# A change to a kernel

A Trainium2 kernel in Tile for eight cores. Each change is traced through the code before it is run; then its result is given, and at the end why.

## The inputs

From the reference program:

~~~python
D_MODEL = 1024
BATCH = 1
SEQ = 512
DEPTH = 1
ATTN_HEADS = 8
HEAD_DIM = 64
ATTN_WIDTH = ATTN_HEADS * HEAD_DIM
MOBA_BLOCK = 256
MOBA_TOPK = 3
MOBA_QCHUNK = 128
REL_BUCKETS = 32
REL_MAX_DISTANCE = 2048
GMLP_WIDTH = D_MODEL // 2
GMLP_GROUPS = 8
GMLP_GROUP_DIM = GMLP_WIDTH // GMLP_GROUPS
GMLP_CHUNK = 128
PEER_HEADS = 8
PEER_NKEYS = 128
PEER_EXPERTS = PEER_NKEYS * PEER_NKEYS
PEER_QDIM = 128
PEER_HALF = PEER_QDIM // 2
PEER_TOPK = 16
PEER_TOKCHUNK = 128
IN_WIDTH = 3 * ATTN_WIDTH + 2 * GMLP_WIDTH + 2 * D_MODEL
NORM_EPS = 1e-6
NEG_INF = -1e30
kernel_name = "hybrid_moba_gmlp_peer_block"
_drawn_inputs = setup_float32
def setup_float32(seed: int = 0) -> dict:
    key = jax.random.key(0)
    ks = jax.random.split(key, 24)
    f32 = jnp.float32
    L = DEPTH
    def nrm(k, shape, scale):
        return jax.random.normal(k, shape, f32) * scale
    return {
        "x": nrm(ks[0], (BATCH, SEQ, D_MODEL), 1.0),
        "c": nrm(ks[1], (BATCH, D_MODEL), 1.0),
        "ada_w": nrm(ks[2], (L, D_MODEL, 6 * D_MODEL), 0.5 * D_MODEL ** -0.5),
        "ada_b": nrm(ks[3], (L, 6 * D_MODEL), 0.02),
        "pre_g1": 1.0 + nrm(ks[4], (L, D_MODEL), 0.02),
        "post_g1": 1.0 + nrm(ks[5], (L, D_MODEL), 0.02),
        "w_in": nrm(ks[6], (L, D_MODEL, IN_WIDTH), D_MODEL ** -0.5),
        "gmlp_ln_g": 1.0 + nrm(ks[7], (L, GMLP_WIDTH), 0.02),
        "gmlp_ln_b": nrm(ks[8], (L, GMLP_WIDTH), 0.02),
        "gmlp_w_s": nrm(ks[9], (L, GMLP_GROUPS, GMLP_CHUNK, GMLP_CHUNK), GMLP_CHUNK ** -0.5),
        "gmlp_b_s": 1.0 + nrm(ks[10], (L, GMLP_GROUPS, GMLP_CHUNK), 0.02),
        "rel_bias": nrm(ks[11], (REL_BUCKETS, ATTN_HEADS), 0.5),
        "w_branch_attn": nrm(ks[12], (L, ATTN_WIDTH, D_MODEL), ATTN_WIDTH ** -0.5),
        "w_branch_gmlp": nrm(ks[13], (L, GMLP_WIDTH, D_MODEL), GMLP_WIDTH ** -0.5),
        "w_out": nrm(ks[14], (L, D_MODEL, D_MODEL), D_MODEL ** -0.5),
        "pre_g2": 1.0 + nrm(ks[15], (L, D_MODEL), 0.02),
        "post_g2": 1.0 + nrm(ks[16], (L, D_MODEL), 0.02),
        "peer_w_query": nrm(ks[17], (L, D_MODEL, PEER_HEADS * PEER_QDIM), D_MODEL ** -0.5),
        "peer_sub_keys": nrm(ks[18], (L, 2, PEER_NKEYS, PEER_HALF), PEER_HALF ** -0.5),
        "peer_u": nrm(ks[19], (L, PEER_EXPERTS, D_MODEL), D_MODEL ** -0.5),
        "peer_v": nrm(ks[20], (L, PEER_EXPERTS, D_MODEL), D_MODEL ** -0.5),
    }
def setup_float32(seed=0):
    import zlib
    import numpy as np
    out = dict(_drawn_inputs(seed))
    spreads = {}
    factors = {'gmlp_ln_g': 3.466, 'gmlp_ln_b': 3.648, 'gmlp_b_s': 2.87, 'post_g2': 8.0}
    for name, (base, spread) in spreads.items():
        noise = np.random.default_rng([zlib.crc32(name.encode()), seed]).standard_normal(out[name].shape)
        drawn = base * np.exp(spread * noise) if base else spread * noise
        out[name] = jnp.asarray(drawn.astype(out[name].dtype))
    for name, factor in factors.items():
        out[name] = (out[name] * factor).astype(out[name].dtype)
    return out
def setup_inputs():
    return {k: jnp.asarray(v).astype(jnp.bfloat16) for k, v in setup_float32(0).items()}
~~~

## The kernel

This version passes the check below. Parts that the changes do not touch are left out, as marked.

~~~python
import numpy as np
import ml_dtypes
from concourse import mybir
import concourse.bass as bass
BF = mybir.dt.bfloat16
F16 = mybir.dt.float16
F32 = mybir.dt.float32
I32 = mybir.dt.int32
AF = mybir.ActivationFunctionType
OP = mybir.AluOpType
AX = mybir.AxisListType
E8 = ("core_a", "core_b", "hbm")
GRP = [list(range(8))]
EPS = 1e-6
BREAKS = list(range(17)) + [22, 30, 40, 54, 73, 99, 134, 182, 246, 332, 450]
CANDS = ((0, 1, 16), (1, 1, 8), (2, 2, 5), (4, 4, 3), (8, 8, 1))
def input_shard_spec():
    return {
        "x": (None, E8, None),
        "c": (None, E8),
        "ada_w": (None, E8, None),
        "rel_bias": (None, E8),
        "gmlp_ln_g": (None, E8),
        "gmlp_ln_b": (None, E8),
        "gmlp_w_s": (None, E8, None, None),
        "gmlp_b_s": (None, E8, None),
        "peer_u": (None, E8, None),
        "peer_v": (None, E8, None),
    }
def _consts():
    bf = ml_dtypes.bfloat16
    ident = np.eye(128)
    flip = np.eye(128)[::-1]
    triu = np.triu(np.ones((128, 128)))
    stk = np.concatenate([np.eye(64), np.eye(64)], 0)
    iota = np.tile(np.arange(128)[None], (128, 1))
    oneh = np.zeros((128, 640))
    for n in range(640):
        rel = 511 - n
        if rel < 0:
            oneh[32, n] = -1e30
        else:
            b = max(i for i, s in enumerate(BREAKS) if s <= rel)
            oneh[b, n] = 1.0
    c1 = np.ascontiguousarray(ident).astype(bf)
    c2 = np.concatenate([flip, triu, stk, iota, oneh], 1).astype(bf)
    kidx = np.tile(np.arange(128)[None], (128, 1))
    code = np.tile(np.arange(54)[None], (128, 1))
    ci = np.concatenate([kidx, code], 1).astype(np.int32)
    blk = np.kron(np.eye(16), np.ones((8, 8))).astype(np.float32)
    return c1, c2, ci, blk
def kernel(tc, ins, outs):
    nc = tc.nc
    V, A, P, T, S = nc.vector, nc.scalar, nc.gpsimd, nc.tensor, nc.sync
    c1, c2, ci, cb = _consts()
    d1 = nc.inline_tensor(c1, "cst1")
    d2 = nc.inline_tensor(c2, "cst2")
    d3 = nc.inline_tensor(ci, "cst3")
    d4 = nc.inline_tensor(cb, "cst4")
    with tc.sbuf_pool(name="sb", bufs=1) as sb, tc.psum_pool(name="ps", bufs=8) as ps, \
            tc.sbuf_pool(name="t4", bufs=3) as p4, tc.sbuf_pool(name="t8", bufs=2) as p8, \
            tc.sbuf_pool(name="u8", bufs=4) as pu:
        ET = mybir.EngineType
        with tc.manual_schedule():
            _n = [0]
            def bank(dt=F32):
                _n[0] += 1
                return ps.tile([128, 512 if dt == F32 else 1024], dt, tag="bk", name=f"bk{_n[0]}")
            def tl(shape, dt, name, tag=None):
                if tag:
                    return sb.tile(shape, dt, name=name, tag=tag)
                return sb.tile(shape, dt, name=name)
            def t4(name, dt=F32, shape=(128, 1024)):
                return p4.tile(list(shape), dt, name=name, tag="t4")
            def exch(dst, src, name, gates=(), **kw):
                with tc.collective(replica_groups=GRP, shared_outs=[dst], sems=1, stream=name) as cc:
                    cc.remote_dma_broadcast_einops(dst, src, remote_sem=cc.sems[0], **kw)
                    for gd, gsrc in gates:
                        P.tensor_copy(gd, gsrc)
                    cc.wait_inc(cc.sems[0], 16, acquire=[dst])
            HEADX = dict(rearrange="R (p a) S f -> S (R p) a f", sizes={"a": 4, "p": 16})
            A2A = dict(rearrange="R p S f -> S p R f")
            AG = dict(repeat="R p f -> S p R f")
            AGT = dict(repeat="R p a t -> S p a (R t)")
            cT = tl([128, 1], BF, "cT")
            ident = tl([128, 128], BF, "ident")
            va = tl([56, 128], BF, "va")
            vb = tl([24, 128], BF, "vb")
            def rows(n):
                return ins[n].rearrange("o (a p) -> (o a) p", p=128)
            ada1 = t4("ada1", BF, (128, 2048))
            xo = tl([64, 1024], BF, "xo", "xo")
            A.dma_start(out=cT[:], in_=ins["c"].rearrange("o p -> p o"))
            for hf in range(2):
                S.dma_start(out=ada1[:, 1024 * hf:1024 * hf + 1024], in_=ins["ada_w"][0][:, 1024 * hf:1024 * hf + 1024])
            S.dma_start(out=xo[:], in_=ins["x"][0])
            S.dma_start(out=ident[:], in_=d1[:, :])
            A.preload_act_table_set("exp_and_others")
            S.dma_start(out=va[8:56, :], in_=rows("ada_b"))
# ... lines 100 to 102 left out
            wi = tl([128, 8, 576], BF, "wi", "wi")
            w_in = ins["w_in"][0]
            cst = tl([128, 1088], BF, "cst")
            S.dma_start(out=cst[:], in_=d2[:, :])
            ws = tl([128, 128], BF, "ws")
            bs = tl([1, 128], BF, "bs")
            S.dma_start(out=bs[:], in_=ins["gmlp_b_s"][0, 0:1, :])
            pid = nc.sync.partition_id()
            def ldwi(c0, o0, n):
                S.dma_start(out=wi[:, :, o0:o0 + n], in_=w_in[:, bass.ds(pid * n + c0, n)].rearrange("(a p) n -> p a n", p=128))
            for s in (2, 4, 0, 1):
                ldwi(512 * s, 64 * s, 64)
            lb = tl([1, 64], BF, "lb")
            S.dma_start(out=lb[:], in_=ins["gmlp_ln_b"][0:1, :])
            lgb = tl([128, 64], BF, "lgb")
            skd = tl([128, 2, 64], BF, "skd")
            ksti = tl([128, 182], I32, "ksti")
            blk = tl([128, 128], F32, "blk")
            kidx, code = ksti[:, 0:128], ksti[:, 128:182]
            flip, triu, stk = cst[:, 0:128], cst[:, 128:256], cst[:, 256:320]
            iota, oneh = cst[:, 320:448], cst[0:33, 448:1088]
            ones = tl([128, 128], BF, "ones")
            V.memset(ones[:], 1.0)
            epsc = tl([128, 1], F32, "epsc")
            V.memset(epsc[:], EPS)
            nhalf = tl([128, 8], F32, "nhalf")
            V.memset(nhalf[:], -0.5)
            qbd = tl([128, 8, 2, 128], F16, "qbd")
            P.memset(qbd[:], 0.0)
            bd = tl([128, 3, 128], BF, "bd")
            P.memset(bd[:], 0.0)
            def bc8(x):
                return x.unsqueeze(2).to_broadcast([128, 8, 64])
            def v3(x):
                return x.rearrange("p (a t) -> p a t", a=8)
            def sumsq(sq):
                pr_ = bank()
                for kt in range(8):
                    T.matmul(pr_[:, 0:64], ones[:], sq[:, kt, :], start=kt == 0, stop=kt == 7)
                return pr_[:, 0:64]
            def rsq(ms, name):
                ln = tl([128, 64], F32, name + "ln", "lnt")
                A.activation(ln[:], ms, AF.Ln, bias=epsc[:, 0:1], scale=1.0 / 1024)
                r = tl([128, 64], F32, name + "r")
                A.activation(r[:], ln[:], AF.Exp, scale=-0.5)
                return r[:].unsqueeze(1).to_broadcast([128, 8, 64])
            def modmm(w, cts):
                pm = bank()
                for k, ct in enumerate(cts):
                    T.matmul(pm[:, 2 * k:2 * k + 2], w[:, 128 * ct:128 * ct + 128], chl[:], start=True, stop=True)
                return pm
            def modout(pm, nct, name):
                mo = tl([128, nct], F32, name + "o")
                V.tensor_reduce(mo[:], pm[:, 0:2 * nct].rearrange("p (c t) -> p c t", t=2), AX.X, OP.add)
                return mo, None if name == "mdb" else tl([128, 8, nct], F32, name + "g")
            def modin(mod, mg, vsl):
                V.tensor_reduce(mod, mg[:].rearrange("p r c -> p c r"), AX.X, OP.add)
                V.tensor_tensor(mod, mod, vsl, OP.add)
            th = tl([128, 1], F32, "th")
            A.activation(th[:], cT[:], AF.Tanh, scale=0.5)
            A.preload_act_table_set("natural_log_exp_and_others")
            A.dma_start(out=rb[0:32, :], in_=ins["rel_bias"][:, :])
            A.dma_start(out=ws[:], in_=ins["gmlp_w_s"][0, 0])
            cnd = tl([128, 1], F32, "cnd")
            V.scalar_tensor_tensor(cnd[:], th[:], 1.0, cT[:], OP.add, OP.mult)
            chl = tl([128, 2], F16, "chl")
            V.tensor_scalar(chl[:, 0:1], cnd[:], 0.5, None, OP.mult)
# ... lines 170 to 177 left out
            hT = p8.tile([128, 8, 512], F16, name="hT", tag="t8")
# ... lines 179 to 196 left out
            def warm(n):
                pwm = bank()
                for _ in range(n):
                    T.matmul(pwm[:], ones[:], cst[:, 0:512], start=True, stop=True)
# ... lines 201 to 213 left out
            scr = nc.dram_tensor("lscr", [1, 640], BF)
# ... lines 215 to 241 left out
            ada2 = p8.tile([128, 4096], BF, name="ada2", tag="t8")
            us = [pu.tile([128, 4, 1024], BF, name=f"u{i}", tag="u8") for i in range(4)]
            def ldwb(i):
                S.dma_start(out=wb[i][:], in_=ins[("w_branch_attn", "w_branch_gmlp")[i]][0].rearrange("(q a) n -> q a n", a=4))
            def ldw(w, n, i0, i1):
                S.dma_start(out=w[:, i0:i1], in_=ins[n][0, 128 * i0:128 * i1, :].rearrange("(a p) n -> p a n", p=128))
            def ldwq(i):
                S.dma_start(out=wq[i][:], in_=ins["peer_w_query"][0, 512 * i:512 * i + 512, :].rearrange("(a p) n -> p a n", p=128))
            def ldu(i):
                if i == 0:
                    S.dma_start(out=us[i][:], in_=ins["peer_u"][0, 512 * i:512 * i + 512, :].rearrange("(a p) d -> p a d", p=128))
                    return
                for b in range(4):
                    S.dma_start(out=us[i][32 * b:32 * b + 32].rearrange("e a (g c) -> e (a g) c", g=4),
                                in_=ins["peer_u"][0, 512 * i:512 * i + 512, 256 * b:256 * b + 256].rearrange("(g e) c -> e g c", e=32))
            def lduh(i, h):
                S.dma_start(out=us[i][:, 2 * h:2 * h + 2],
                            in_=ins["peer_u"][0, 512 * i:512 * i + 512, :].rearrange("(a p) d -> p a d", p=128)[:, 2 * h:2 * h + 2])
            def ldwbh(i, h):
                S.dma_start(out=wb[i][:, 2 * h:2 * h + 2],
                            in_=ins[("w_branch_attn", "w_branch_gmlp")[i]][0].rearrange("(q a) n -> q a n", a=4)[:, 2 * h:2 * h + 2])
# ... lines 263 to 266 left out
            for hf in range(2):
                ycc.wait_inc(ycc.sems[7 + hf], 16, acquire=[hT[:, 4 * hf:4 * hf + 4]])
            S.dma_start(out=eb[:], in_=bass.AP(tensor=scr[0:1, :].tensor, offset=0, ap=[[1, 128], [1, 512]]))
            ldwi(512 * 3, 64 * 3, 64)
# ... lines 271 to 303 left out
            P.tensor_copy(wb[0][0:1, 0, 0:1], st[0:1, 0, 0:1])
            ycc.wait_inc(ycc.sems[6], 16, acquire=[stg[:]])
            ldwb(0)
            def ldada(c0, c1):
                S.dma_start(out=ada2[:, c0:c1], in_=ins["ada_w"][0][:, 2048 + c0:2048 + c1])
            ldada(0, 3072)
# ... lines 310 to 323 left out
            def zumm(k0, k1):
                for kt in range(k0, k1):
                    T.matmul(pzu[0:64, :], wi[:, kt, 192:256], hT[:, kt, :], start=kt == 0, stop=kt == 7)
# ... lines 327 to 331 left out
            def scores(i):
                n = 128 * (i + 1)
                pS = pSs[i] = bank()
                T.matmul(pS[:, 0:n], flip, eb[:, 384 - 128 * i:512], start=True, stop=False)
                T.matmul(pS[:, 0:n], qT[:, 128 * i:128 * i + 128], kT[:, 0:n], start=False, stop=True)
            gts = t4("gts", F32, (128, 8, 2, 64))
            pgs = [None, None]
            def gmm(s, k0, k1):
                if k0 == 0:
                    pgs[s] = bank()
                for kt in range(k0, k1):
                    T.matmul(pgs[s][:], wi[:, kt, 320 + 128 * s:448 + 128 * s], hT[:, kt, :], start=kt == 0, stop=kt == 7)
            def gact(s):
                A.activation(gts[:, :, s, :], pgs[s][:].rearrange("p (r t) -> p r t", r=8), AF.Tanh, scale=0.5)
            def smax(i):
                n = 128 * (i + 1)
                V.tensor_reduce(nm[:, i:i + 1], pSs[i][:, 0:n], AX.X, OP.max, negate=True)
                pe = pes[i] = tl([128, 512], F16, f"pe{i}", f"pe{i}")
                A.activation(pe[:, 0:n], pSs[i][:, 0:n], AF.Exp, bias=nm[:, i:i + 1], accum_out=zz[:, i:i + 1])
            ptps, ptss = {}, {}
            def pscale(i):
                n = 128 * (i + 1)
                V.reciprocal(rz[:, i:i + 1], zz[:, i:i + 1])
                V.tensor_scalar(pes[i][:, 0:n], pes[i][:, 0:n], rz[:, i:i + 1], None, OP.mult)
            def ptr(i):
                pt = ptps[i] = bank(F16)
                for j in range(i + 1):
                    T.transpose(pt[:, 128 * j:128 * j + 128], pes[i][:, 128 * j:128 * j + 128], ident16[:])
            def ptev(i):
                n = 128 * (i + 1)
                pts = ptss[i] = tl([128, 512], F16, f"pts{i}", f"pts{i % 2}")
                V.tensor_copy(pts[:, 0:n], ptps[i][:, 0:n])
            def pvm(i):
                for j in range(i + 1):
                    T.matmul(pya[0:64, 128 * i:128 * i + 128], vsb[:, j, :], ptss[i][:, 128 * j:128 * j + 128],
                             start=j == 0, stop=j == i)
# ... lines 368 to 375 left out
            rv = tl([128, 4], F32, "rv")
            vn = tl([128, 4, 64], F16, "vn")
            smax(3)
            smax(2)
            V.tensor_reduce(sm[:], stg[:].rearrange("p r f -> p f r"), AX.X, OP.add)
            smax(1)
            V.tensor_scalar(mu[:], sm[:, 0:4], 1.0 / 512, None, OP.mult)
            smax(0)
            V.tensor_tensor(mu2[:], mu[:], mu[:], OP.mult)
            pscale(3)
            V.scalar_tensor_tensor(var[:], sm[:, 4:8], 1.0 / 512, mu2[:], OP.mult, OP.subtract)
            pscale(2)
            V.tensor_scalar(var[:], var[:], EPS, None, OP.add)
            P.tensor_tensor(gz2[:], gz[:], mu[:].unsqueeze(2).to_broadcast([128, 4, 64]), OP.subtract)
            P.tensor_tensor(gz2[:], gz2[:], lgb[:].unsqueeze(1).to_broadcast([128, 4, 64]), OP.mult)
            P.tensor_tensor(rv[:], var[:], nhalf[:, 0:4], OP.pow)
            P.tensor_tensor(vn[:], gz2[:], rv[:].unsqueeze(2).to_broadcast([128, 4, 64]), OP.mult)
            A.preload_act_table_set("gelu_apprx_tanh_and_others")
            gu = tl([64, 512], F32, "gu", "gu")
            A.activation(gu[:], pzu[0:64, :], AF.Gelu_apprx_tanh)
            ptr(3)
            pscale(1)
            ptr(2)
            pscale(0)
            gmm(0, 2, 4)
            ptr(1)
            ptr(0)
            pya = bank()
            ptev(3)
            pvm(3)
# ... lines 406 to 411 left out
            for i in range(4):
                T.matmul(pmx[0:64, 128 * i:128 * i + 128], vn[:, i, :], wsT[:], start=False, stop=i == 3)
            gmm(0, 4, 8)
            yas = tl([64, 8, 2, 64], F16, "yas", "hl")
            pya3 = pya[0:64, :].rearrange("p (r t) -> p r t", r=8)
            yg = tl([64, 512], F32, "yg", "f21")
            ygs = tl([64, 8, 2, 64], F16, "ygs", "ygs")
            yg3 = yg[:].rearrange("p (r t) -> p r t", r=8)
            A.copy(yas[:, :, 0, :], pya3)
            V.tensor_tensor(yas[:, :, 1, :], pya3, yas[:, :, 0, :], OP.subtract)
            V.tensor_tensor(yg[:], pmx[0:64, :], gu[:], OP.mult)
            A.copy(ygs[:, :, 0, :], yg3)
            gact(0)
            V.tensor_tensor(ygs[:, :, 1, :], yg3, ygs[:, :, 0, :], OP.subtract)
            gmm(1, 0, 8)
            gact(1)
            pvb = bank(BF)
            T.transpose(pvb[:, 0:24], vb[:], ident[0:24, 0:24])
            vt2 = tl([128, 24], F32, "vt2")
            V.tensor_copy(vt2[:], pvb[:, 0:24])
            pm2 = modmm(ada2, range(24))
            mo2, _ = modout(pm2, 24, "mdb")
            yex = [(ydst[0], yas[:].rearrange("p r s t -> p r (s t)"), HEADX), (ydst[1], ygs[:].rearrange("p r s t -> p r (s t)"), HEADX),
                   *[(ydst[2 + s], gts[:, :, s, :], A2A) for s in range(2)], (mg2[:], mo2[:], AG)]
            for k, (d_, s_, kw) in enumerate(yex):
                if k == 1:
                    P.tensor_copy(wo[0:1, 3, 0:1], yas[0:1, 0, 1, 0:1])
                    ldw(wo, "w_out", 3, 5)
                ycc.remote_dma_broadcast_einops(d_, s_, remote_sem=ycc.sems[k], **kw)
            P.tensor_copy(wo[0:1, 5, 0:1], mo2[0:1, 0:1])
            for k, (d_, _, _) in enumerate(yex):
                ycc.wait_inc(ycc.sems[k], 16, acquire=[d_])
            ldw(wo, "w_out", 5, 8)
            ldu(0)
# ... lines 446 to 450 left out
            us_ = [tl([128, 8, 64], F32, f"mu_{bi}", f"f2{bi}") for bi in range(2)]
            def branch(bi, yr, hf):
                pA = pAs[bi, hf] = bank()
                for ct in range(4):
                    for a in range(4):
                        for hl in range(2):
                            T.matmul(pA[:, 64 * ct:64 * ct + 64], wb[bi][:, a, 512 * hf + 128 * ct:512 * hf + 128 * ct + 128],
                                     yr[:, a, hl, :], start=a == 0 and hl == 0, stop=a == 3 and hl == 1)
            def bmul(bi, hf):
                h4 = slice(4 * hf, 4 * hf + 4)
                V.scalar_tensor_tensor(us_[bi][:, h4], gtr[:, 8 * bi + 4 * hf:8 * bi + 4 * hf + 4, :], 1.0,
                                       pAs[bi, hf][:, 0:256].rearrange("p (a t) -> p a t", a=4), OP.add, OP.mult)
            def zbank(n):
                b_ = bank()
                T.matmul(b_[:, 0:n], bd[:, 0, :], cst[:, 0:n], start=True, stop=False)
                return b_
# ... lines 467 to 472 left out
            def madd(hf):
                V.tensor_tensor(us_[0][:, hs[hf]], us_[0][:, hs[hf]], us_[1][:, hs[hf]], OP.add)
                A.activation(mh[:, hs[hf], 0, :], us_[0][:, hs[hf]], AF.Copy, scale=0.5)
            def mlo(hf):
                V.scalar_tensor_tensor(mh[:, hs[hf], 1, :], us_[0][:, hs[hf]], 0.5, mh[:, hs[hf], 0, :], OP.mult, OP.subtract)
# ... lines 478 to 499 left out
            a2 = tl([128, 8], F32, "a2")
            V.scalar_tensor_tensor(a2[:], mod2[:, 16:24], 1.0, vt2[:, 8:16], OP.add, OP.mult)
            xa = tl([128, 8, 64], F32, "xa", "gu")
            P.tensor_tensor(xa[:], xT[:], bc8(a2[:]), OP.mult)
            uts = {}
            def utrans(ch, a0=0, a1=4, dve=()):
                if a0 == 0:
                    uts[ch] = tl([128, 8, 4, 128], BF, f"ut{ch}", f"t{'CB'[ch // 2]}{ch % 2}")
                for a in range(a0, a1):
                    pu_ = bank(BF)
                    for kt in range(8):
                        T.transpose(pu_[:, 128 * kt:128 * kt + 128], us[ch][:, a, 128 * kt:128 * kt + 128], ident[:])
                    (V.tensor_copy if a in dve else A.copy)(uts[ch][:, :, a, :], pu_[:].rearrange("p (k e) -> p k e", k=8))
            def vtrans(ch):
                ut = uts[ch] = tl([128, 4, 4, 128, 2], BF, f"ut{ch}", f"t{'CB'[ch // 2]}{ch % 2}")
                utf = ut[:].rearrange("p f a e s -> p f a (e s)").bitcast(F32)
                uf = us[ch][:].bitcast(F32)
                for a in range(4):
                    V.transpose(utf[:, :, a, :].rearrange("p f (g i) -> p g f i", g=4),
                                uf[:, a, :].rearrange("p (g j f) -> p g f j", g=4, f=4))
            w_ = tl([128, 8, 64], F32, "w_", "f20")
            sq1 = tl([128, 8, 64], BF, "sq1", "nsq")
            xw = tl([128, 8, 64], BF, "xw", "pe0")
            wsq = tl([128, 8, 64], BF, "wsq", "pe1")
            wa = tl([128, 8, 64], F32, "wa", "f21")
            for pi_, (d0_, d1_) in enumerate(pieces):
                h4 = slice(d0_, d1_)
                py_ = pYs[pi_][:, 0:64 * (d1_ - d0_)].rearrange("p (a t) -> p a t", t=64)
                V.tensor_tensor(w_[:, h4], py_, bc8(cf1[:])[:, h4], OP.mult)
                A.activation(sq1[:, h4], py_, AF.Square)
                A.activation(wsq[:, h4], w_[:, h4], AF.Square)
                (V if pi_ else P).tensor_tensor(xw[:, h4], w_[:, h4], xT[:, h4], OP.mult)
            V.tensor_tensor(wa[:], w_[:], bc8(a2[:]), OP.mult)
            ms1 = sumsq(sq1)
            ln1 = tl([128, 64], F32, "ln1")
            A.activation(ln1[:], ms1, AF.Ln, bias=epsc[:, 0:1], scale=1.0 / 1024)
            r1t = tl([128, 64], F32, "r1t")
            A.activation(r1t[:], ln1[:], AF.Exp, scale=-0.5)
            sww = sumsq(wsq)
            sxw = sumsq(xw)
            r1 = r1t[:].unsqueeze(1).to_broadcast([128, 8, 64])
            t_ = tl([128, 64], F32, "t_")
            V.tensor_tensor(t_[:], sww, r1t[:], OP.mult)
            V.scalar_tensor_tensor(t_[:], sxw, 2.0, t_[:], OP.mult, OP.add)
            V.tensor_tensor(t_[:], t_[:], r1t[:], OP.mult)
            V.tensor_tensor(t_[:], t_[:], sx[:], OP.add)
            r2 = rsq(t_[:], "n2")
            P.tensor_tensor(wa[:], wa[:], r1, OP.mult)
            V.tensor_tensor(wa[:], wa[:], xa[:], OP.add)
            h2 = tl([128, 8, 64], F32, "h2", "ygs")
            h2h = tl([128, 8, 64], F16, "h2h", "qT")
            for h4 in hs[::-1]:
                V.tensor_tensor(h2[:, h4], wa[:, h4], r2[:, h4], OP.mult)
            for kt in (5, 6, 7):
                A.activation(h2h[:, kt, :], h2[:, kt, :], AF.Identity, bias=sh2[:, kt:kt + 1])
            V.tensor_tensor(h2h[:, 0:5], h2[:, 0:5], bc8(sh2)[:, 0:5], OP.add)
            ycc.remote_dma_broadcast_einops(h2g[:], h2h[:], remote_sem=ycc.sems[5], **AGT)
            P.tensor_copy(us[1][0:1, 0, 0:1], h2h[0:1, 0, 0:1])
            ycc.wait_inc(ycc.sems[5], 16, acquire=[h2g[:]])
            ycm.__exit__(None, None, None)
            ldu(1)
            S.dma_start(out=ksti[:], in_=d3[:, :])
            xl = tl([128, 4, 128], BF, "xl", "rwh")
            S.dma_start(out=xl[:], in_=ins["x"][0].rearrange("(c i) (g f) -> (i g) c f", c=4, g=8))
            S.dma_start(out=blk[:], in_=d4[:, :])
            h2p = tl([128, 8, 512], F16, "h2p", "wi")
            for a in range(8):
                S.dma_start(out=h2p[16 * a:16 * a + 16].rearrange("p k t -> p (k t)"), in_=h2g[:, a, :])
            ldada(3072, 4096)
            ldu(2)
            ldu(3)
            h2l = tl([128, 8, 64], F16, "h2l", "kT")
            for h4 in hs:
                V.tensor_tensor(h2[:, h4], h2[:, h4], bc8(sh2)[:, h4], OP.add)
                V.tensor_tensor(h2l[:, h4], h2[:, h4], h2h[:, h4], OP.subtract)
            wr = tl([128, 64, 8], F16, "wr", "lrow")
            V.tensor_tensor(wr[:].rearrange("p t a -> p a t"), w_[:], r1, OP.mult)
            pq = zbank(512)
            utrans(0)
            for hl, k4 in ((0, 0), (1, 0), (0, 1), (1, 1)):
                for j in range(8):
                    for kt in range(4 * k4, 4 * k4 + 4):
                        T.matmul(pq[:, 64 * j:64 * j + 64], wq[kt // 4][:, kt % 4, 128 * j:128 * j + 128], (h2h, h2l)[hl][:, kt, :],
                                 start=False, stop=hl == 1 and j == 7 and kt == 7)
            psk = bank(BF)
            skT = tl([128, 128], BF, "skT")
            T.transpose(psk[:, 0:128], skd[:].rearrange("p s d -> p (s d)"), ident[:])
            V.tensor_copy(skT[:], psk[:, 0:128])
            pxl = bank()
            for ch in range(4):
                T.matmul(pxl[:, 128 * ch:128 * ch + 128], wr[:, 16 * ch:16 * ch + 16, :].rearrange("p t a -> p (t a)"), ident16[:],
                         start=True, stop=True)
            pq3 = v3(pq[:])
            for g in range(2):
                r = slice(64 * g, 64 * g + 64)
                A.copy(qbd[r, :, 0, r], pq3[r])
                V.tensor_tensor(qbd[r, :, 1, r], pq3[r], qbd[r, :, 0, r], OP.subtract)
            A.preload_act_table_set("gelu_apprx_tanh_and_others")
            Ab = tl([128, 16, 4, 8, 16], BF, "Ab", "tA")
            H = Ab
            def uphase(a):
                pa = bank()
                for kt in range(8):
                    T.matmul(pa[:], uts[0][:, kt, a, :] if a < 4 else uts[a // 4][:, kt // 2, a % 4, :, kt % 2], (h2g if a < 4 else h2p)[:, kt, :], start=kt == 0, stop=kt == 7)
                A.activation(Ab[:, a].rearrange("p c r i -> p r c i"), pa[:].rearrange("p (r c i) -> p r c i", r=8, c=4),
                             AF.Gelu_apprx_tanh)
            uphase(0)
            wrl = tl([128, 4, 128], F32, "wrl", "f21")
            A.copy(wrl[:], pxl[:].rearrange("p (c f) -> p c f", c=4))
            x1 = tl([128, 4, 128], F32, "x1", "f20")
            P.tensor_tensor(x1[:], wrl[:], xl[:], OP.add)
            vtrans(1)
            uphase(1)
            sct = t4("sct", F32, (128, 8, 128))
            for half in range(2):
                psc = bank()
                for jj in range(4):
                    j = 4 * half + jj
                    for hl in range(2):
                        T.matmul(psc[:, 128 * jj:128 * jj + 128], qbd[:, j, hl, :], skT[:], start=hl == 0, stop=hl == 1)
                V.scalar_tensor_tensor(sct[:, 4 * half:4 * half + 4, :].bitcast(I32),
                                       psc[:].bitcast(I32).rearrange("p (j k) -> p j k", j=4), -128,
                                       kidx.unsqueeze(1).to_broadcast([128, 4, 128]), OP.bitwise_and, OP.bitwise_or)
            for a in (2, 3):
                uphase(a)
# ... lines 625 to 637 left out
            ti = tl([128, 4, 2, 16], I32, "ti")
            V.tensor_scalar(ti[:], tv[:].bitcast(I32), 127, None, OP.bitwise_and)
            ti1 = tl([128, 4, 16], I32, "ti1")
            V.tensor_scalar(ti1[:], ti[:, :, 0, :], 7, None, OP.logical_shift_left)
            cand = tl([128, 4, 54], F32, "cand")
            ee = tl([128, 4, 54], I32, "ee")
            off = 0
            for r1s, cnt, r2n in CANDS:
                o = slice(off, off + cnt * r2n)
                off += cnt * r2n
                sh = [128, 4, cnt, r2n]
                V.tensor_tensor(cand[:, :, o].rearrange("p h (a b) -> p h a b", a=cnt),
                                tv[:, :, 0, r1s:r1s + cnt].unsqueeze(3).to_broadcast(sh),
                                tv[:, :, 1, 0:r2n].unsqueeze(2).to_broadcast(sh), OP.add)
                V.tensor_tensor(ee[:, :, o].rearrange("p h (a b) -> p h a b", a=cnt),
                                ti1[:, :, r1s:r1s + cnt].unsqueeze(3).to_broadcast(sh),
                                ti[:, :, 1, 0:r2n].unsqueeze(2).to_broadcast(sh), OP.bitwise_or)
            V.scalar_tensor_tensor(cand[:].bitcast(I32), cand[:].bitcast(I32), -64,
                                   code.unsqueeze(1).to_broadcast([128, 4, 54]), OP.bitwise_and, OP.bitwise_or)
            sel = tl([128, 4, 16], F32, "sel")
            wk = tl([128, 4, 54], F32, "wk")
# ... lines 659 to 695 left out
            for g in range(2):
                r = slice(64 * g, 64 * g + 64)
                V.tensor_copy(bd[r, 0:2, r], e1[r])
                V.tensor_tensor(bd[r, 2, r].rearrange("p (h k) -> p h k", h=4), gw[r],
                                gs[r].unsqueeze(2).to_broadcast([64, 4, 16]), OP.mult)
            pp = bank()
            for m in range(3):
                T.matmul(pp[:, 64 * m:64 * m + 64], bd[:, m, :], stk, start=True, stop=True)
            pairs = tl([128, 3, 64], BF, "pairs")
            V.tensor_copy(pairs[:].rearrange("p m t -> p (m t)"), pp[:, 0:192])
            Gr = [tl([128, 8, 16, 16], BF, f"Gr{ch}", f"Gr{ch}") for ch in range(4)]
            vs = []
            def ldv(i):
                v = pu.tile([128, 4, 1024], BF, name=f"v{i}", tag="u8")
                vs.append(v)
                S.dma_start(out=v[:], in_=ins["peer_v"][0, 512 * i:512 * i + 512, :].rearrange("(a p) d -> p a d", p=128))
            for i in range(4):
                ldv(i)
            ohs = {}
            def onehot(ch):
                oh = ohs[ch] = p8.tile([128, 2, 128, 16], BF, name=f"oh{ch}", tag="t8")
                def pbc(m):
                    return pairs[:, m, 16 * ch:16 * ch + 16].unsqueeze(1).to_broadcast([128, 128, 16])
                V.tensor_tensor(oh[:, 1], rep[:], pbc(1), OP.is_equal)
                V.tensor_tensor(oh[:, 0], rep[:], pbc(0), OP.is_equal)
                V.tensor_tensor(oh[:, 0], oh[:, 0], pbc(2), OP.mult)
            def gates(ch):
                oh = ohs[ch]
                Gs = t4(f"Gs{ch}", BF, (128, 8, 16, 16))
                for q4 in range(4):
                    pG = bank()
                    for tt in range(4):
                        tq = 4 * q4 + tt
                        T.matmul(pG[:, 128 * tt:128 * tt + 128], oh[:, 1, :, tq], oh[:, 0, :, tq], start=True, stop=True)
                    A.copy(Gs[:, :, :, 4 * q4:4 * q4 + 4].rearrange("p r a t -> p (r a) t"),
                           pG[:].rearrange("p (t c) -> p c t", t=4))
                exch(Gr[ch][:].rearrange("p r a t -> p r (a t)"), Gs[:].rearrange("p r a t -> p r (a t)"), f"g{ch}", **A2A)
            def hmul(ch, a4):
                aa = slice(4 * a4, 4 * a4 + 4)
                V.tensor_tensor(H[:, aa, ch], Ab[:, aa, ch], Gr[ch][:, :, aa, :].rearrange("p r a t -> p a r t"), OP.mult)
            onehot(0)
            uphase(12)
            uphase(13)
            gates(0)
            onehot(1)
            modin(mod2[:, 24:32], mg3, vt[:, 48:56])
            cf2 = tl([128, 8], F32, "cf2")
            V.tensor_tensor(cf2[:], mod2[:, 24:32], vt2[:, 16:24], OP.mult)
            c2r = tl([128, 16, 8], F16, "c2r")
            V.tensor_copy(c2r[:], cf2[:].unsqueeze(1).to_broadcast([128, 16, 8]))
            for a in (14, 15):
                uphase(a)
            gates(1)
            pc2 = bank()
            T.matmul(pc2[:, 0:128], c2r[:].rearrange("p t a -> p (t a)"), ident16[:], start=True, stop=True)
            cf2b = tl([128, 128], F32, "cf2b")
            A.copy(cf2b[:], pc2[:, 0:128])
            for a4 in range(4):
                hmul(0, a4)
            onehot(2)
            for a4 in range(4):
                hmul(1, a4)
            A.preload_act_table_set("natural_log_exp_and_others")
            yp = tl([128, 4, 1024], BF, "yp", "wi")
            os_ = tl([128, 4, 128], BF, "os", "xo")
            of = p8.tile([128, 4, 8, 128], BF, name="of", tag="t8")
            ss = tl([128, 4], F32, "ss")
            fin = {}
            def vmm(ch, pv, cols, a):
                T.matmul(pv, H[:, a, ch].rearrange("p r i -> p (r i)"), vs[a // 4][:, a % 4, cols], start=a == 0, stop=a == 15)
            def vsend(ch):
                yr = tl([128, 8, 128], BF, f"yr{ch}", f"Gr{ch}")
                exch(yr[:], yp[:, ch], f"y{ch}", rearrange="R (S i) (g f) -> S (i g) R f", sizes={"i": 16, "g": 8})
                return yr
            def post1(ch, yr):
                if ch < 3:
                    y = tl([128, 128], F32, f"yy{ch}", f"pe{ch % 2}")
                    V.tensor_reduce(y[:], yr[:].rearrange("p r f -> p f r"), AX.X, OP.add)
                    y = y[:]
                else:
                    y = bank()[:, 0:128]
                    for r in range(8):
                        T.matmul(y, ident[:], yr[:, r, :], start=r == 0, stop=r == 7)
                sq = tl([128, 128], BF, f"sqf{ch}", "nsq")
                A.activation(sq[:], y, AF.Square, accum_out=ss[:, ch:ch + 1])
                t = tl([128, 128], F32, f"tf{ch}", f"pe{2 + ch % 2}")
                V.tensor_tensor(t[:], y, cf2b[:], OP.mult)
                fin[ch] = t
            def post2(ch):
                pss = bank()
                T.matmul(pss[:, 0:1], blk[:], ss[:, ch:ch + 1], start=True, stop=True)
                ln = tl([128, 1], F32, f"lnf{ch}")
                A.activation(ln[:], pss[:, 0:1], AF.Ln, bias=epsc[:, 0:1], scale=1.0 / 1024)
                r3 = tl([128, 1], F32, f"r3{ch}")
                A.activation(r3[:], ln[:], AF.Exp, scale=-0.5)
                V.scalar_tensor_tensor(os_[:, ch], fin[ch][:], r3[:], x1[:, ch], OP.mult, OP.add)
                if ch == 3:
                    ol = tl([16, 8, 1024], BF, "ol", "tA")
                    exch(ol[:], os_[:, ch], "o3", repeat="R (i g) f -> S i R (g f)", sizes={"i": 16, "g": 8})
                    S.dma_start(out=outs[0][0].rearrange("(r c i) d -> c i r d", r=8, c=4)[ch], in_=ol[:])
                    return
                exch(of[:, ch], os_[:, ch], f"o{ch}", **AG)
                S.dma_start(out=outs[0][0].rearrange("(r c i) (g f) -> c (i g) r f", r=8, c=4, g=8)[ch], in_=of[:, ch])
            yr = None
            for ch in range(3):
                pv = [bank(), bank()]
                for a in range(16):
                    if a == 12 and ch < 2:
                        gates(ch + 2)
                    if a == 12 and ch:
                        post2(ch - 1)
                    for hf in range(2):
                        vmm(ch, pv[hf][:], slice(512 * hf, 512 * hf + 512), a)
                A.copy(yp[:, ch, 0:512], pv[0][:])
                V.tensor_copy(yp[:, ch, 512:1024], pv[1][:])
                yr = vsend(ch)
                if ch == 0:
                    onehot(3)
                post1(ch, yr)
                if ch < 2:
                    for a4 in range(4):
                        hmul(ch + 2, a4)
            pv = bank()
            for a in range(16):
                vmm(3, pv[:], slice(0, 512), a)
            post2(2)
            A.copy(yp[:, 3, 0:512], pv[:])
            for q in (2, 3):
                pv = bank()
                for a in range(16):
                    vmm(3, pv[:, 0:256], slice(256 * q, 256 * q + 256), a)
                (V.tensor_copy if q == 2 else A.copy)(yp[:, 3, 256 * q:256 * q + 256], pv[:, 0:256])
            yr = vsend(3)
            post1(3, yr)
            post2(3)
~~~

## The check

Each version is built for the chip and then run in the instruction-level simulator with its race detector on. The run must end, and the outputs must be finite and agree with the reference within bounds. A version can fail by a data race, a semaphore race, a deadlock, NaN or inf, wrong values, a read of memory that it has not written, or a refusal by the build. The simulator fills memory that was never written with NaN and refuses most reads of bytes that still belong to an earlier tile. Tile gives a tile its slot at its first write; tiles of one tag take their slots in the order in which the code first writes them, while other ready work may be reordered; a deadlock over slots is found when the kernel is built. The race detector takes semaphore waits and drains, with what follows from them, as order. Queue order serves between TensorE's matmuls and transposes, except in the row-tile case below; on another engine it does not order a compute instruction's write after an earlier compute instruction's read, whatever the distance. It also counts as data races, when nothing orders them, two engines on one PSUM bank and 32-partition quadrant, reads included; two matmuls from different row tiles of one tiling mode into one bank and quadrant; and two Pool instructions in which different Q7 cores both read or both write the same 16 partitions, the cores being counted from each operand's start partition. A wait on an engine's compute instruction covers its earlier compute instructions. Most reads of SBUF or PSUM bytes last written under another tensor's name are refused, padding included.

## Change 1, to the kernel above

~~~diff
--- before.py
+++ after.py
@@ -48,7 +48,8 @@
     code = np.tile(np.arange(54)[None], (128, 1))
     ci = np.concatenate([kidx, code], 1).astype(np.int32)
     blk = np.kron(np.eye(16), np.ones((8, 8))).astype(np.float32)
-    return c1, c2, ci, blk
+    blk2 = np.kron(np.ones((8, 8)), np.eye(16)).astype(np.float32)
+    return c1, c2, ci, np.concatenate([blk, blk2], 1)
 def kernel(tc, ins, outs):
     nc = tc.nc
     V, A, P, T, S = nc.vector, nc.scalar, nc.gpsimd, nc.tensor, nc.sync
@@ -117,7 +118,7 @@
             lgb = tl([128, 64], BF, "lgb")
             skd = tl([128, 2, 64], BF, "skd")
             ksti = tl([128, 182], I32, "ksti")
-            blk = tl([128, 128], F32, "blk")
+            blk = tl([128, 2, 128], F32, "blk")
             kidx, code = ksti[:, 0:128], ksti[:, 128:182]
             flip, triu, stk = cst[:, 0:128], cst[:, 128:256], cst[:, 256:320]
             iota, oneh = cst[:, 320:448], cst[0:33, 448:1088]
@@ -390,6 +391,9 @@
             P.tensor_tensor(gz2[:], gz2[:], lgb[:].unsqueeze(1).to_broadcast([128, 4, 64]), OP.mult)
             P.tensor_tensor(rv[:], var[:], nhalf[:, 0:4], OP.pow)
             P.tensor_tensor(vn[:], gz2[:], rv[:].unsqueeze(2).to_broadcast([128, 4, 64]), OP.mult)
+            xb = tl([128, 512], BF, "xb", "rwh")
+            P.tensor_copy(xb[:, 0:384].rearrange("p (t a) -> p a t", a=8), xT[:, :, 0:48])
+            P.tensor_copy(xb[:, 384:512].rearrange("p (a t) -> p a t", a=8), xT[:, :, 48:64])
             A.preload_act_table_set("gelu_apprx_tanh_and_others")
             gu = tl([64, 512], F32, "gu", "gu")
             A.activation(gu[:], pzu[0:64, :], AF.Gelu_apprx_tanh)
@@ -544,11 +548,13 @@
             V.tensor_tensor(t_[:], t_[:], r1t[:], OP.mult)
             V.tensor_tensor(t_[:], t_[:], sx[:], OP.add)
             r2 = rsq(t_[:], "n2")
-            P.tensor_tensor(wa[:], wa[:], r1, OP.mult)
-            V.tensor_tensor(wa[:], wa[:], xa[:], OP.add)
+            for h4 in hs:
+                P.tensor_tensor(wa[:, h4], wa[:, h4], r1[:, h4], OP.mult)
+            for h4 in hs:
+                V.tensor_tensor(wa[:, h4], wa[:, h4], xa[:, h4], OP.add)
             h2 = tl([128, 8, 64], F32, "h2", "ygs")
             h2h = tl([128, 8, 64], F16, "h2h", "qT")
-            for h4 in hs[::-1]:
+            for h4 in hs:
                 V.tensor_tensor(h2[:, h4], wa[:, h4], r2[:, h4], OP.mult)
             for kt in (5, 6, 7):
                 A.activation(h2h[:, kt, :], h2[:, kt, :], AF.Identity, bias=sh2[:, kt:kt + 1])
@@ -559,9 +565,7 @@
             ycm.__exit__(None, None, None)
             ldu(1)
             S.dma_start(out=ksti[:], in_=d3[:, :])
-            xl = tl([128, 4, 128], BF, "xl", "rwh")
-            S.dma_start(out=xl[:], in_=ins["x"][0].rearrange("(c i) (g f) -> (i g) c f", c=4, g=8))
-            S.dma_start(out=blk[:], in_=d4[:, :])
+            S.dma_start(out=blk[:].rearrange("p s m -> p (s m)"), in_=d4[:, :])
             h2p = tl([128, 8, 512], F16, "h2p", "wi")
             for a in range(8):
                 S.dma_start(out=h2p[16 * a:16 * a + 16].rearrange("p k t -> p (k t)"), in_=h2g[:, a, :])
@@ -572,8 +576,9 @@
             for h4 in hs:
                 V.tensor_tensor(h2[:, h4], h2[:, h4], bc8(sh2)[:, h4], OP.add)
                 V.tensor_tensor(h2l[:, h4], h2[:, h4], h2h[:, h4], OP.subtract)
-            wr = tl([128, 64, 8], F16, "wr", "lrow")
-            V.tensor_tensor(wr[:].rearrange("p t a -> p a t"), w_[:], r1, OP.mult)
+            wr = tl([128, 512], F16, "wr", "lrow")
+            V.tensor_tensor(wr[:, 0:384].rearrange("p (t a) -> p a t", a=8), w_[:, :, 0:48], r1[:, :, 0:48], OP.mult)
+            V.tensor_tensor(wr[:, 384:512].rearrange("p (a t) -> p a t", a=8), w_[:, :, 48:64], r1[:, :, 48:64], OP.mult)
             pq = zbank(512)
             utrans(0)
             for hl, k4 in ((0, 0), (1, 0), (0, 1), (1, 1)):
@@ -587,8 +592,9 @@
             V.tensor_copy(skT[:], psk[:, 0:128])
             pxl = bank()
             for ch in range(4):
-                T.matmul(pxl[:, 128 * ch:128 * ch + 128], wr[:, 16 * ch:16 * ch + 16, :].rearrange("p t a -> p (t a)"), ident16[:],
-                         start=True, stop=True)
+                cc_ = slice(128 * ch, 128 * ch + 128)
+                T.matmul(pxl[:, cc_], wr[:, cc_], ident16[:], start=True, stop=False)
+                T.matmul(pxl[:, cc_], xb[:, cc_], ident[:], start=False, stop=True)
             pq3 = v3(pq[:])
             for g in range(2):
                 r = slice(64 * g, 64 * g + 64)
@@ -604,10 +610,8 @@
                 A.activation(Ab[:, a].rearrange("p c r i -> p r c i"), pa[:].rearrange("p (r c i) -> p r c i", r=8, c=4),
                              AF.Gelu_apprx_tanh)
             uphase(0)
-            wrl = tl([128, 4, 128], F32, "wrl", "f21")
-            A.copy(wrl[:], pxl[:].rearrange("p (c f) -> p c f", c=4))
             x1 = tl([128, 4, 128], F32, "x1", "f20")
-            P.tensor_tensor(x1[:], wrl[:], xl[:], OP.add)
+            A.copy(x1[:], pxl[:].rearrange("p (c f) -> p c f", c=4))
             vtrans(1)
             uphase(1)
             sct = t4("sct", F32, (128, 8, 128))
@@ -741,15 +745,17 @@
             modin(mod2[:, 24:32], mg3, vt[:, 48:56])
             cf2 = tl([128, 8], F32, "cf2")
             V.tensor_tensor(cf2[:], mod2[:, 24:32], vt2[:, 16:24], OP.mult)
-            c2r = tl([128, 16, 8], F16, "c2r")
-            V.tensor_copy(c2r[:], cf2[:].unsqueeze(1).to_broadcast([128, 16, 8]))
+            c2r = tl([128, 2, 128], F16, "c2r")
+            V.tensor_copy(c2r[:, 0].rearrange("p (t a) -> p t a", a=8), cf2[:].unsqueeze(1).to_broadcast([128, 16, 8]))
+            V.tensor_copy(c2r[:, 1].rearrange("p (a t) -> p a t", a=8), cf2[:].unsqueeze(2).to_broadcast([128, 8, 16]))
             for a in (14, 15):
                 uphase(a)
             gates(1)
             pc2 = bank()
-            T.matmul(pc2[:, 0:128], c2r[:].rearrange("p t a -> p (t a)"), ident16[:], start=True, stop=True)
-            cf2b = tl([128, 128], F32, "cf2b")
-            A.copy(cf2b[:], pc2[:, 0:128])
+            for s in range(2):
+                T.matmul(pc2[:, 128 * s:128 * s + 128], c2r[:, s], ident16[:], start=True, stop=True)
+            cf2b = tl([128, 2, 128], F32, "cf2b")
+            A.copy(cf2b[:].rearrange("p s f -> p (s f)"), pc2[:, 0:256])
             for a4 in range(4):
                 hmul(0, a4)
             onehot(2)
@@ -773,17 +779,15 @@
                     V.tensor_reduce(y[:], yr[:].rearrange("p r f -> p f r"), AX.X, OP.add)
                     y = y[:]
                 else:
-                    y = bank()[:, 0:128]
-                    for r in range(8):
-                        T.matmul(y, ident[:], yr[:, r, :], start=r == 0, stop=r == 7)
+                    y = pyr[:, 0:128]
                 sq = tl([128, 128], BF, f"sqf{ch}", "nsq")
                 A.activation(sq[:], y, AF.Square, accum_out=ss[:, ch:ch + 1])
                 t = tl([128, 128], F32, f"tf{ch}", f"pe{2 + ch % 2}")
-                V.tensor_tensor(t[:], y, cf2b[:], OP.mult)
+                V.tensor_tensor(t[:], y, cf2b[:, ch // 3], OP.mult)
                 fin[ch] = t
             def post2(ch):
                 pss = bank()
-                T.matmul(pss[:, 0:1], blk[:], ss[:, ch:ch + 1], start=True, stop=True)
+                T.matmul(pss[:, 0:1], blk[:, ch // 3], ss[:, ch:ch + 1], start=True, stop=True)
                 ln = tl([128, 1], F32, f"lnf{ch}")
                 A.activation(ln[:], pss[:, 0:1], AF.Ln, bias=epsc[:, 0:1], scale=1.0 / 1024)
                 r3 = tl([128, 1], F32, f"r3{ch}")
@@ -791,10 +795,15 @@
                 V.scalar_tensor_tensor(os_[:, ch], fin[ch][:], r3[:], x1[:, ch], OP.mult, OP.add)
                 if ch == 3:
                     ol = tl([16, 8, 1024], BF, "ol", "tA")
-                    exch(ol[:], os_[:, ch], "o3", repeat="R (i g) f -> S i R (g f)", sizes={"i": 16, "g": 8})
+                    exch(ol[:], os_[:, ch], "o3", repeat="R (g i) f -> S i R (g f)", sizes={"i": 16, "g": 8})
                     S.dma_start(out=outs[0][0].rearrange("(r c i) d -> c i r d", r=8, c=4)[ch], in_=ol[:])
                     return
+                if ch == 2:
+                    zcc.remote_dma_broadcast_einops(of[:, ch], os_[:, ch], remote_sem=zcc.sems[3], **AG)
+                    return
                 exch(of[:, ch], os_[:, ch], f"o{ch}", **AG)
+                ostore(ch)
+            def ostore(ch):
                 S.dma_start(out=outs[0][0].rearrange("(r c i) (g f) -> c (i g) r f", r=8, c=4, g=8)[ch], in_=of[:, ch])
             yr = None
             for ch in range(3):
@@ -815,16 +824,28 @@
                 if ch < 2:
                     for a4 in range(4):
                         hmul(ch + 2, a4)
-            pv = bank()
-            for a in range(16):
-                vmm(3, pv[:], slice(0, 512), a)
-            post2(2)
-            A.copy(yp[:, 3, 0:512], pv[:])
-            for q in (2, 3):
-                pv = bank()
+            yr = tl([128, 8, 128], BF, "yr3", "Gr3")
+            zcm = tc.collective(replica_groups=GRP, shared_outs=[yr[:], of[:, 2]], sems=4, stream="z")
+            zcc = zcm.__enter__()
+            zp = ((0, 4), (4, 6), (6, 8))
+            pyr = None
+            for k, (g0, g1) in enumerate(zp):
+                cols = slice(128 * g0, 128 * g1)
+                pv = bank()[:, 0:128 * (g1 - g0)]
                 for a in range(16):
-                    vmm(3, pv[:, 0:256], slice(256 * q, 256 * q + 256), a)
-                (V.tensor_copy if q == 2 else A.copy)(yp[:, 3, 256 * q:256 * q + 256], pv[:, 0:256])
-            yr = vsend(3)
+                    vmm(3, pv, cols, a)
+                (V.tensor_copy if k == 1 else A.copy)(yp[:, 3, cols], pv)
+                zcc.remote_dma_broadcast_einops(yr[16 * g0:16 * g1], yp[:, 3, cols], remote_sem=zcc.sems[k],
+                                                rearrange="R (S i) (g f) -> S (g i) R f", sizes={"i": 16, "f": 128})
+                if k == 0:
+                    post2(2)
+            zcc.wait_inc(zcc.sems[3], 16, acquire=[of[:, 2]])
+            for k, (g0, g1) in enumerate(zp):
+                zcc.wait_inc(zcc.sems[k], 16, acquire=[yr[16 * g0:16 * g1]])
+            zcm.__exit__(None, None, None)
+            ostore(2)
+            pyr = bank()
+            for r in range(8):
+                T.matmul(pyr[:, 0:128], ident[:], yr[:, r, :], start=r == 0, stop=r == 7)
             post1(3, yr)
             post2(3)
~~~

### Trace

1. Hunks in order.
   - `_consts`: `cb` becomes [128, 256] fp32, `blk` beside `blk2`.
   - `blk` tile: [128, 2, 128], 512 B per partition more.
   - New `xb` [128, 512] BF, tag "rwh", filled by two Pool copies from `xT`.
   - `wa` product and sum are split over `hs`; the `h2` loop turns forward.
   - The `xl` tile and load go; the `blk` load is reshaped.
   - `wr` becomes flat [128, 512]: (t a) for t 0..47, (a t) for t 48..63.
   - `pxl`: two matmuls per 128-column group.
   - `wrl` goes; `x1` (tag "f20") is copied from `pxl`.
   - `c2r` and `cf2b` gain a second layout; `pc2` uses 256 columns.
   - `post1`/`post2`: index `ch // 3`, `y` from `pyr`.
   - `post2`: the last exchange reads "(g i)"; chunk 2 sends on `zcc.sems[3]`; `ostore` is split off.
   - Tail: one collective "z", four semaphores, three column pieces, `yr3` in tag "Gr3".

2. Constants. In the old layout p = 8i + g and `kron(eye(16), ones(8,8))` joins the 8 g of one token. In the new one p = 16g + i, and `kron(ones((8, 8)), eye(16))` joins p and p' exactly when p mod 16 agrees. The load `"p s m -> p (s m)"` puts `blk` at s=0 and `blk2` at s=1. The matrix is symmetric, so lhsT orientation is harmless. This closes.

3. `xb`: is the source legal for Pool? `P.tensor_tensor(xa[:], xT[:], ...)` already reads `xT` on Pool, so it is in SBUF. The line writing `xT` is left out; `xw` and `xa` both use it as plain x, transposed. Both copies start at partition 0 over 128 partitions, so each Q7 core keeps its own 16. They cover t 0..47 and 48..63, all 512 columns.
   Does the earlier first write of tag "rwh" meet a live tile? `xl` took the slot only after `h2g` had arrived; `xb` takes it before the gelu. The other users of the tag are in lines left out. In the printed lines no other "rwh" tile is written or read between `xb` and `pxl`. No fault follows from what is printed, but this remains open.

4. Column order of `xb` and `wr`. For ch = 0, columns 0..127 are t 0..15 by a, p = 8t + a. For ch = 2, columns 256..383 are t 32..47. For ch = 3, columns 384 + 16a + (t - 48), so p = 16a + i. Both tiles use the same slices `0:384` and `384:512`, so they match.

5. `pxl` accumulation. Could a later `start=True` destroy an earlier group? Each start clears written-bits over the bank, not data. Group ch runs start, then `start=False` into the same 128 columns, where the bits were just set, before group ch+1 starts. So no group is open when bits are cleared; the Trainium skill (PSUM) states that the clearing hits only groups with matmuls still to come. `xb` with `ident` is bf16 by bf16, `wr` with `ident16` fp16 by fp16, both into fp32. x came as bf16, so `xb` loses nothing.

6. `x1` in slot "f20", previously `w_`. The last printed readers of `w_` are the two `wr` products on V, written before `A.copy(x1[:], ...)`; neither depends on `x1`, so the slot wait is met. Removal of `wrl` leaves `wa` alone in "f21" from there on; no printed line waited on it. The removed `xl` load had no reader but the removed add.

7. `wa` halves. Pool multiplies half 0, then half 1; V adds `xa` half by half, each reading what Pool wrote, a cross-engine dependency that Tile guards. V on half 0 and Pool on half 1 touch disjoint bytes. `hs` is defined in lines left out, but the `h2` and `h2l` loops already use it to fill all of [128, 8, 64]. Activations for kt 5..7 read `h2` after both halves. This closes.

8. `c2r`, `cf2b`. `c2r[:, 0]` column 8t + a holds cf2[:, a]; `c2r[:, 1]` column 16a + t holds cf2[:, a]. The transposing matmul gives pc2[p, f] = cf2[f, a(p)] for each half. The second `start=True` clears bits only; the first half is a finished single matmul. The copy covers 256 columns. `ch // 3` is 0 for 0..2 and 1 for 3. The growth is 512 B + 256 B, small.

9. Exchange pieces. k=0: columns 0..511, `yr[0:64]`; k=1: 512..767, `yr[64:96]`; k=2: 768..1023, `yr[96:128]`. Source row 16S + i, column 128g + f goes to partition 16(g - g0) + i of the slice, plane R, f. All 128 partitions of `yr` get written.
   Does "(g i)" force a DMA pattern that steps partitions in a later dim? If g and i went into one descriptor walk, one side would step i, a partition, behind g; the Trainium skill's DMA page says such an SBUF pattern mis-addresses. In "(i g)" i leads on both sides, but one side steps g, also a partition, behind it. Whether `remote_dma_broadcast_einops` cuts the transfer per g is not printed. The same doubt touches "R (g i) f -> S i R (g f)". The text gives a consistent mapping and nothing shows a single walk, so it is a risk rather than a finding.

10. Semaphores. Each core issues sems 0, 3, 1, 2, once each, then waits 3, 0, 1, 2, each for 16. Each semaphore has a single exchange, so no other transfer can fill its count. All waits come after all sends, so no core waits before having sent what its peers need. Send 3 needs `post2(2)`, which needs `post1(2)`, whose `y2` exchange finished before "z" opens.

11. Slots at "z". `yr3` replaces `Gr3`, last read by `hmul(3, ...)` at the end of trip ch = 1, before entry. `of` already has its slot from `post2(0)` in trip 1; it follows `oh2`, read by `gates(2)` in trip 0. `of[:, 2]` had no earlier access, and its bytes were outside o0 and o1. `ostore(2)` comes after `acquire=[of[:, 2]]`.

12. Names and banks. `zcc` is bound before `post2(2)` runs at k=0. `pyr = None` is rebound to a bank before `post1(3, yr)`. The eight `pyr` matmuls follow all three acquires and sum R in fp32. Square on A and the multiply on V read one bank; Tile orders two engines on one bank. PSUM banks pv, pss, pv, pv, pyr, pss each have evacuating readers before reuse eight banks later.

13. Last layout. os_[:, 3] has p = 16g + i; `x1[:, 3]`, `cf2b[:, 1]`, `blk[:, 1]` and `yr` all use it, and the closing exchange takes "(g i)" to row i, column 128g + f. `ol` [16, 8, 1024] meets `"(r c i) d -> c i r d"[3]`. Chunks 0..2 keep "(i g)" throughout.

14. Weighing. No fault is certain. The riskiest new access is the remote write into `yr[16 * g0:16 * g1]`; its arrival is closed by `zcc.wait_inc(zcc.sems[k], 16, acquire=[yr[16 * g0:16 * g1]])`, and its mapping agrees with every chunk-3 consumer. Left open are the hidden users of "rwh" and how the helper lowers "(g i)". The forecast is a pass.

Verdict before the run: it passes the check (chance of passing: 75 in 100).

### Result

The version passed the check.

## Why change 1 passed

A near version failed with a data race:

~~~text
concourse.bass_interp.WorkerRaceCondition: Worker process crashed during simulation: 1 (exit code 1), 2 (exit code 1), 3 (exit code 1), 4 (exit code 1), 8 (exit code 1)
[cut]
~~~

From that version to this one:

~~~diff
--- before.py
+++ after.py
@@ -846,8 +846,6 @@
             ostore(2)
             pyr = bank()
-            for k, (g0, g1) in enumerate(zp):
-                for r in range(8):
-                    T.matmul(pyr[:, 0:128], ident[16 * g0:16 * g1, :], yr[16 * g0:16 * g1, r, :], start=k == 0 and r == 0,
-                             stop=k == 2 and r == 7)
+            for r in range(8):
+                T.matmul(pyr[:, 0:128], ident[:], yr[:, r, :], start=r == 0, stop=r == 7)
             post1(3, yr)
             post2(3)
~~~

The easiest place to break was the chunk-3 sum into `pyr`. The pieces arrive on partitions 0..63, 64..95 and 96..127, and the obvious form multiplies each piece as it lands. The near version did that: `ident[16 * g0:16 * g1, :]` against `yr[16 * g0:16 * g1, r, :]`, all into `pyr[:, 0:128]`. Those operands start at partitions 0, 64 and 96, so the matmuls sit in different row tiles and write the same bank and all four quadrants. The stated check counts two matmuls from different row tiles into one bank and quadrant as a data race where the row tiles belong to one tiling mode, and queue order does not serve there. The pieces at 64 and 96 both contract 32 rows, so they are the one pair of row tiles to which that rule applies; the 64-row piece is another mode. The message names only crashed workers, not the pair.

The passing line `T.matmul(pyr[:, 0:128], ident[:], yr[:, r, :], start=r == 0, stop=r == 7)` contracts all 128 partitions: one row tile, so queue order is enough. Its read of the whole `yr` is held until sems 0, 1 and 2 have their counts, through `acquire=[yr[16 * g0:16 * g1]]`; `wait_inc` itself executes nothing. The Trainium skill's PSUM page reports error 1004 or wrong sums for such row-tile writes.

The trace in hindsight. The forecast was right. Step 12 came nearest: it notes that the eight `pyr` matmuls follow the acquires, but it never asks which row tile they use, and step 14 ranks the remote write into `yr` as riskiest instead. The real risk, partial-partition matmuls into one bank, was not examined.
Step 5's "Each start clears written-bits over the bank, not data" holds, and no group is open then. Step 10's counts hold: eight senders adding 2 give 16 on each of four semaphores. Its order of waits is not real: a `wait_inc` itself holds no core, the later accesses of its `acquire` buffers wait, and nothing in this kernel makes "y2" finish before "z" opens. Step 3 slips in the same way, since no printed line held the `xl` load until `h2g` had arrived.
Step 3 rested on left-out lines for "rwh" and `xT`, step 7 for `hs`; step 9 left the lowering of "(g i)" as a guess. The pass settles these doubts for the simulator only; the chip was not run.

To carry over. When a matmul sum is fed by pieces arriving on different partition ranges, check whether the matmuls contract partial ranges: different row tiles of one tiling mode must not write one PSUM bank and quadrant unordered, while a full 128-partition contraction may rely on queue order.
